# A change to a kernel

A Trainium2 kernel in raw Bass for eight cores. Each change is traced through the code before it is run; then its result is given, and at the end why.

## The inputs

From the reference program:

~~~python
D_MODEL = 1024
BATCH = 8
SEQ = 2048
DEPTH = 1
DEC_BATCH = 128
DEC_SEQ = 4
PAST_LEN = 16384
PAGE_SIZE = 128
N_META = 16
POOL_WIDTH = D_MODEL // 2
POOL_WINDOWS = (2, 4, 8, 16)
POOL_GROUPS = len(POOL_WINDOWS)
POOL_GROUP_DIM = POOL_WIDTH // POOL_GROUPS
POOL_BUF = max(POOL_WINDOWS) - 1
GLA_HEADS = 4
GLA_WIDTH = D_MODEL // 2
GLA_DV = GLA_WIDTH // GLA_HEADS
GLA_DK = GLA_DV // 2
GLA_KW = GLA_HEADS * GLA_DK
GLA_GATE_RANK = 16
GLA_TAU = 16.0
GLA_CHUNK = 64
D_FF = -(-8 * D_MODEL // (3 * 256)) * 256
EPS = 1e-6
_IN_SIZES = (POOL_WIDTH, GLA_KW, GLA_KW, GLA_WIDTH, GLA_WIDTH, GLA_GATE_RANK, D_MODEL, D_MODEL)
IN_DIM = sum(_IN_SIZES)
IN_SPLIT_IDX = tuple(int(s) for s in np.cumsum(_IN_SIZES)[:-1])
kernel_name = 'hybrid_pool_gla_gated_decoder_step'
def setup_inputs(seed: int = 0) -> dict:
    key = jax.random.key(seed)
    ks = jax.random.split(key, 20)
    f32 = jnp.float32
    nrm = lambda k, s, sc: jax.random.normal(k, s, f32) * sc
    return {
        'x_prompt': nrm(ks[0], (BATCH, SEQ, D_MODEL), 1.0),
        'x_sample': nrm(ks[1], (DEC_BATCH, DEC_SEQ, D_MODEL), 1.0),
        'state_pool': nrm(ks[2], (DEPTH, DEC_BATCH, POOL_BUF, POOL_WIDTH), 1.0),
        'state_gla': nrm(ks[3], (DEPTH, DEC_BATCH, GLA_HEADS, GLA_DK, GLA_DV), 1.0),
        'meta_tokens': nrm(ks[4], (N_META, D_MODEL), 1.0),
        'g_mix': 1.0 + nrm(ks[5], (DEPTH, D_MODEL), 0.05),
        'w_in': nrm(ks[6], (DEPTH, D_MODEL, IN_DIM), D_MODEL ** -0.5),
        'w_gk_up': nrm(ks[7], (DEPTH, GLA_GATE_RANK, GLA_KW), GLA_GATE_RANK ** -0.5),
        'b_gk': nrm(ks[8], (DEPTH, GLA_KW), 0.01),
        'w_pool_group': nrm(ks[9], (DEPTH, POOL_GROUPS, POOL_GROUP_DIM, POOL_GROUP_DIM), POOL_GROUP_DIM ** -0.5),
        'pool_scale': 1.0 + nrm(ks[10], (DEPTH, POOL_WIDTH), 0.1),
        'w_pool_proj': nrm(ks[11], (DEPTH, POOL_WIDTH, D_MODEL), POOL_WIDTH ** -0.5),
        'g_gla_norm': 1.0 + nrm(ks[12], (DEPTH, GLA_DV), 0.05),
        'w_gla_proj': nrm(ks[13], (DEPTH, GLA_WIDTH, D_MODEL), GLA_WIDTH ** -0.5),
        'w_out': nrm(ks[14], (DEPTH, D_MODEL, D_MODEL), D_MODEL ** -0.5),
        'g_ffn': 1.0 + nrm(ks[15], (DEPTH, D_MODEL), 0.05),
        'w_ffn_in': nrm(ks[16], (DEPTH, D_MODEL, 2 * D_FF), D_MODEL ** -0.5),
        'w_ffn_out': nrm(ks[17], (DEPTH, D_FF, D_MODEL), D_FF ** -0.5),
        'g_final': 1.0 + nrm(ks[18], (D_MODEL,), 0.05),
    }
~~~

## The kernel

This version passes the check below. Parts that the changes do not touch are left out, as marked.

~~~python
import numpy as np
from contextlib import ExitStack
import concourse.bass as bass
import concourse.mybir as mybir
from concourse.bass_utils import run_bass_kernel_spmd
F32 = mybir.dt.float32
BF16 = mybir.dt.bfloat16
AF = mybir.ActivationFunctionType
ALU = mybir.AluOpType
AX = mybir.AxisListType
D = 1024
NH = 4
DK = 64
DV = 128
DFF = 2816
EPS = 1e-6
SR = 80
NS = 64
PT = 1024
MC = PT + SR
SC = PT
MG = PT + NS
FF_GROUPS = [(0, 6), (6, 8), (14, 8)]
NRING = 4
NX = 3
C_ID = 0
C_MA = 128
C_MAS = 256
C_SEG = 336
C_D0 = 354
C_D0S = 866
C_GN = 946
C_GK = 1074
C_BG = 1202
C_PS = 1204
C_NB = 1208
NCS = 1210
BLK = {'S': (SC, SR), 'T': (SC, NS), 'A': (0, 512), 'B': (512, 512), 'X': (0, 364), 'Y': (364, 364), 'Z': (728, 360)}
UNITS = {0: ['S', 0, 1, 2, 3, 4, 5, 6, 7], 1: [0, 1, 2, 3, 4, 5, 6, 7]}
COLS = {0: ['X', 'Y', 'Z'], 1: ['A', 'B']}
def ucol(u):
    return (SC, SR, 8) if u == 'S' else (u * 128, 128, u)
def mcol(u):
    return (SC, NS, 8) if u == 'S' else (u * 128, 128, u)
def units_in(p, blk):
    c0, n = BLK[blk]
    return [u for u in UNITS[p] if mcol(u)[0] < c0 + n and mcol(u)[0] + mcol(u)[1] > c0]
def blocks_of(p, u):
    return [b for b in COLS[p] if u in units_in(p, b)]
# ... lines 50 to 64 left out
    c[:, C_D0:C_D0 + 512] = d0
    d0s = np.ones(SR, np.float32)
    d0s[0:NS:4] = 0.0
    d0s[NS] = 0.0
    c[:, C_D0S:C_D0S + SR] = d0s
    return c
def slab_list():
    out = []
    for p in range(2):
        first = [('a', 0), ('a', 3), ('a', 2), ('a', 1), ('ssb', 0)] if p == 0 else [('a', 3), ('a', 0), ('a', 2), ('a', 1)]
        out += [(p, k, x) for k, x in first + [('a', j) for j in range(4, 12)]]
        out += [(p, k, x) for k, x in [('f', 0), ('f', 1), ('f', 2), ('g', 0), ('g', 1)] + [('f', j) for j in range(3, 15)]]
    return out
SLABS = slab_list()
def plan():
    out = []
    add = out.append
    ring = {'sent': 1, 'limit': 1, 'next': 0, 'done': set()}
    sg = {'i': 0, 'held': [None, None]}
    def send():
        while ring['sent'] < min(len(SLABS), ring['limit']):
            j = ring['sent']
            if j >= NRING and j - NRING not in ring['done']:
                break
            add(('slab', j))
            ring['sent'] += 1
    def take(p, kind, x):
        send()
        j = ring['next']
        ring['next'] += 1
        assert SLABS[j] == (p, kind, x) and j < ring['sent'], (SLABS[j], p, kind, x)
        return j
    def drop(j):
        ring['done'].add(j)
        send()
    def stage(freed):
        sg['i'] ^= 1
        before, sg['held'][sg['i']] = sg['held'][sg['i']], freed
        return sg['i'], before
    def put(step):
        add(step)
        if step[0] == 'sB' and step[2] == 'S':
            drop(step[3])
    def spread(dense, side, t0, t1):
        acc, k = 0.0, 0
        for cost in dense:
            acc += cost
            want = max(0, min(len(side), int(len(side) * (acc - t0) / (t1 - t0))))
            while k < want:
                put(side[k])
                k += 1
        while k < len(side):
            put(side[k])
            k += 1
    def gk(p, blk, ci):
        s0 = stage(('scan', p, blk, 0))
        s1 = stage(('scan', p, blk, 1))
        add(('gk', p, blk, ci, s0, s1))
    late_gate = []
    def flush():
        while late_gate:
            add(late_gate.pop(0))
    def gate(p, kind, half, js, jw, blks):
        for blk in blks:
            n = BLK[blk][1]
            for j in range(4):
                key = (p, kind, half, blk, j)
                s = stage(('mg',) + key)
                add(('g1', key, js, s))
                flush()
                yield 1.73 * n / 512
                add(('g2', key, jw))
                late_gate.append(('gm', key, s[0]))
                yield 0.87 * n / 512
# ... lines 139 to 145 left out
    for p in range(2):
        has_s = p == 0
        units, cols = UNITS[p], COLS[p]
        if has_s:
# ... lines 150 to 195 left out
            drop(jv)
            ju = take(0, 'a', 3)
            ring['limit'] = len(SLABS)
            send()
            add(('negb',))
            for g in range(4):
                add(('u', 0, 'S', g, ju))
            for g in range(4):
                add(('swin', g))
            for g in range(3):
                add(('u', 0, 'A', g, ju))
                add(('win', 0, 'A', g))
            add(('u', 0, 'A', 3, ju))
            add(('zr', 0, 'S'))
            add(('u', 0, 'B', 0, ju))
            gk(0, 'S', 0)
            add(('zr', 0, 'A'))
            add(('win', 0, 'A', 3))
            add(('u', 0, 'B', 1, ju))
# ... lines 215 to 258 left out
            drop(jv)
            add(('pbp',))
            jo = take(1, 'a', 2)
            for u in units:
                add(('og', p, u, jo, stage(('G2', p, u))))
        drop(jo)
        jq = take(p, 'a', 1)
        if has_s:
            jss = take(0, 'ssb', 0)
            for j in range(4):
                add(('qk', 0, 'S', j, jq))
        for j in range(4):
            add(('qk', p, 'A', j, jq))
        add(('rot', 6))
        side = [('sA', p, units[0])]
        nU = len(units)
        for t in range(nU + 2):
            if t + 1 < nU:
                side.append(('sA', p, units[t + 1]))
# ... lines 278 to 283 left out
            if 1 <= t <= nU:
                side.append(('sD', p, units[t - 1]))
            if t < nU:
                side.append(('sR', p, units[t]))
        held = {}
        def dense():
            for j in range(4):
                add(('qk', p, 'B', j, jq))
                yield 1.73
                for b in (['A'] if has_s else ['A', 'B']):
                    add(('pm', p, b, j))
                yield 0.44
            drop(jq)
            if has_s:
                for g in range(4):
                    add(('pm', 0, 'T', g))
                yield 0.2
            j0 = take(p, 'a', 4)
            jp = take(p, 'a', 5)
            if has_s:
                for i, cost in enumerate(gate(p, 'a', 0, j0, jp, cols[:1])):
                    if i < 5:
                        add(('winl', i))
                    yield cost
                add(('gf',))
                flush()
                for g in range(4):
                    add(('pm', 0, 'B', g))
                    yield 0.22
                yield from gate(p, 'a', 0, j0, jp, cols[1:])
            else:
                yield from gate(p, 'a', 0, j0, jp, cols)
            drop(j0)
            j1 = take(p, 'a', 6)
            yield from gate(p, 'a', 1, j1, jp, cols)
            drop(j1)
            drop(jp)
            held['b0'] = take(p, 'a', 7)
            held['w'] = take(p, 'a', 8)
            held['b1'] = take(p, 'a', 9)
            if has_s:
                yield from gate(p, 'b', 0, held['b0'], held['w'], cols[:2])
            else:
                yield from gate(p, 'b', 0, held['b0'], held['w'], cols[:1])
                yield from gate(p, 'b', 1, held['b1'], held['w'], cols[:1])
        spread(dense(), side, 2.0, 58.0 if has_s else 61.0)
# ... lines 330 to 341 left out
        j0 = take(p, 'a', 10)
        j1 = take(p, 'a', 11)
# ... lines 344 to 370 left out
        def tick():
            ticks['n'] += 1
            if ticks['n'] % 4 == 0 and side:
                s = side.pop(0)
                add(s)
# ... lines 376 to 379 left out
            def ffn(blk, sub, n, js):
                for j in range(n):
                    key = (p, gi, sub + j, blk)
                    s = stage(('act',) + key)
                    if len(js) == 2:
                        add(('fg', key, js[0], j * 128, s))
                        add(('fu', key, js[1], j * 128, s[0]))
                    else:
                        add(('fg', key, js[0], j * 128, s))
                        add(('fu', key, js[0], 256 + j * 128, s[0]))
                    tick()
# ... lines 391 to 474 left out
class Events:
    def __init__(self, nc, es, known):
        self.nc, self.es, self.known = nc, es, known
        self.sems, self.n, self.told = {}, {}, {}
    def up(self, sem, *key, by=1):
        if sem not in self.sems:
            self.sems[sem] = self.es.enter_context(self.nc.semaphore(sem))
            self.n[sem] = 0
        self.n[sem] += by
        self.told[key] = (sem, self.n[sem])
        return self.sems[sem], by
    def at(self, *key):
        sem, n = self.known.get(key, ('none', 1)) if self.known is not None else ('none', 1)
        if self.known and sem == 'none':
            raise KeyError(key)
        if sem not in self.sems:
            self.sems[sem] = self.es.enter_context(self.nc.semaphore(sem))
            self.n[sem] = 0
        return self.sems[sem], n
def build_program():
    counted, _ = emit(None)
    return emit(counted)[1]
def emit(known):
# ... lines 498 to 500 left out
    up, at = ev.up, ev.at
    def din(name, shape):
        return nc.dram_tensor(name, list(shape), F32, kind="ExternalInput").ap()
    def dout(name, shape):
        return nc.dram_tensor(name, list(shape), F32, kind="ExternalOutput").ap()
# ... lines 506 to 512 left out
    w_pg = din("w_pool_group", [128, 512])
# ... lines 514 to 519 left out
    y_s = dout("y_s", [64, D])
    pbp = dout("pbp", [128, 4, 15])
    gsp = dout("gsp", [128, 2, 128])
    pbs = dout("pbs", [128, 2, 608])
    gss = dout("gss", [128, 16, 2, 128])
    def sb(name, shape, dt=F32):
        return es.enter_context(nc.sbuf_tensor(name, list(shape), dt))
    xres = sb("xres", [128, 9, D])
    hT = sb("hT", [128, 8, MC], BF16)
    R1 = sb("R1", [128, 8960], BF16)
    R2 = sb("R2", [128, 8960], BF16)
    R3 = sb("R3", [128, 9216], BF16)
    R4 = sb("R4", [128, 8960], BF16)
    qeZ = sb("qeZ", [128, 4, MC], BF16)
    ring = [sb(f"ring{i}", [128, 4096], BF16) for i in range(NRING)]
    wz = sb("wz", [128, 256], BF16)
    cs = sb("cs", [128, NCS])
    ident_b = sb("ident_b", [128, 128], BF16)
    gmix_bc = sb("gmix_bc", [128, D])
    gffn_bc = sb("gffn_bc", [128, D])
    gfin_bc = sb("gfin_bc", [128, D])
    wpg_b = sb("wpg_b", [128, 512], BF16)
    stat = sb("stat", [128, 9 * 8])
    gst = sb("gst", [128, 3 * 8])
    negh = sb("negh", [128, 8])
    Ehist = sb("Ehist", [128, 4, 15])
    sgt = [sb(f"sgt{i}", [128, 528]) for i in range(2)]
    attm = [sb(f"attm{i}", [128, 4, 128], BF16) for i in range(2)]
    keS = sb("keS", [128, 256], BF16)
    ofb = [sb(f"ofb{i}", [128, 512], BF16) for i in range(2)]
    Sf = sb("Sf", [128, 2, 128])
# ... lines 551 to 556 left out
    banks = [es.enter_context(nc.psum_tensor(f"ps{i}", [128, 512], F32)) for i in range(8)]
    def f32v(r, off, n):
        return r[:, off // 2:off // 2 + 2 * n].bitcast(F32)
    def bfv(r, off, n):
        return r[:, off // 2:off // 2 + n]
    gn_bc = cs[:, C_GN:C_GN + 128]
    pscale_c = cs[:, C_PS:C_PS + 4]
    wgk_s = cs[:, C_GK:C_GK + 128]
    actb = bfv(R1, 0, 8 * MG).rearrange("p (a n) -> p a n", a=8)
    hb1 = [bfv(R1, k * 2048, 1024) for k in range(8)]
    keT = bfv(R1, 0, 2 * MC).rearrange("p (a n) -> p a n", a=2)
    wtmp = [f32v(R1, i * 2176, 544) for i in range(2)]
    cumb = [f32v(R1, 12672, 1024), f32v(R2, 12288, 1024)]
    Eb = f32v(R2, 0, 4 * 1055).rearrange("p (g n) -> p g n", g=4)
    merged = bfv(R2, 0, 8 * MG).rearrange("p (a n) -> p a n", a=8)
    xst = [f32v(R2, k * 4096, 1024) for k in range(NX)]
    keTM = bfv(R1, 12672, 8 * 256).rearrange("p (u n) -> p u n", u=8)
    prepS = [f32v(R4, 17152, 2 * SR), f32v(R1, 16768, 2 * SR)]
    prepA = [f32v(R4, 8960 + i * 4096, 1024) for i in range(2)]
    prepB = [f32v(R1, 4480 + i * 4096, 1024) for i in range(2)]
    pooled = bfv(R4, 0, 4 * MG).rearrange("p (g n) -> p g n", g=4)
    ofT = bfv(R4, 8960, 4 * MG).rearrange("p (h n) -> p h n", h=4)
    junk = bfv(R4, 0, 1024)
    Sall = f32v(R4, 0, 4096)
    hb0 = [bfv(R3, 9216 + k * 2048, 1024) for k in range(4)]
    vTM = bfv(R3, 0, 9 * 512).rearrange("p (u n) -> p u n", u=9)
# ... lines 583 to 589 left out
    def w8(j):
        return ring[j % NRING][:, :].rearrange("p (k n) -> p k n", k=8)
    def w4(j):
        return ring[j % NRING][:, :].rearrange("p (k n) -> p k n", k=4)
    def prep_bufs(blk):
        return [x.rearrange("p (c n) -> p c n", c=2) for x in {'S': prepS, 'A': prepA, 'B': prepB}[blk]]
    def cum_of(ci, n):
        return cumb[ci][:, 0:2 * n].rearrange("p (c n) -> p c n", c=2)
    def dec_of(p, u):
        return decS[:, :, 16:17] if u == 'S' else dec[p][:, :, u:u + 1]
    def dec_before(p, u):
        return dec_of(0, 7) if (p, u) == (1, 0) else dec_of(p, 'S' if u == 0 else u - 1)
    def unit_before(p, u, n=1):
        i = UNITS[p].index(u) - n
        return (p, UNITS[p][i]) if i >= 0 else ((0, UNITS[0][i]) if p else None)
# ... lines 605 to 607 left out
    def tensor_engine(e):
        held = [None] * 8
        rot = {'n': 8, 'i': 0}
        seen = set()
        def bank(key, freed, b=None):
            if b is None:
                rot['i'] = (rot['i'] + 1) % rot['n']
                b = rot['i']
            if held[b] is not None:
                e.wait_ge(*at(*held[b]))
            held[b] = freed
            bank_of[key] = b
            return banks[b]
        def slab(j, key):
            slab_last[j] = key
            if j not in seen:
                seen.add(j)
                if j > 0:
                    e.wait_ge(*at('slab', j))
        def once(*key):
            if key not in seen:
                seen.add(key)
                return True
            return False
        def feature(key, freed, wk, src, blk, K=8):
            c0, n = BLK[blk]
            out = bank(key, freed)[:, 0:n]
            for k in range(K):
                ins = e.matmul(out, lhsT=wk(k), rhs=src[:, k, c0:c0 + n], start=(k == 0), stop=(k == K - 1))
            return ins
        def token(key, freed, rk, src, u, K=8, n=512):
            c0, r, us = ucol(u) if key[0] == 'v' else mcol(u)
            out = bank(key, freed)[0:r, 0:n]
            for k in range(K):
                ins = e.matmul(out, lhsT=src[:, k, c0:c0 + r], rhs=rk(k), start=(k == 0), stop=(k == K - 1))
            return ins
        def sample(key, freed, r0, r1, src, K, n=512):
            out = bank(key, freed)
            for k in range(K):
                for hf, rk in enumerate((r0, r1)):
                    ins = e.matmul(out[64 * hf:64 * hf + 64, 0:n], lhsT=src[:, k, SC:SC + NS], rhs=rk(k),
                                   start=(k == 0), stop=(k == K - 1))
            return ins
        for s in steps:
# ... lines 652 to 720 left out
            elif what == 'gk':
                p, blk, ci = s[1:4]
                n = BLK[blk][1]
                if once('d_cs'):
                    e.wait_ge(*at('d_cs'))
                e.wait_ge(*at('zrE', p, blk))
                for c in range(2):
# ... lines 728 to 739 left out
            elif what == 'qk':
                p, blk, c, j = s[1:]
                slab(j, ('qk', p, blk, c))
                ins = feature(('qk', p, blk, c), ('qkE', p, blk, c), lambda k: w8(j)[:, k, c * 128:(c + 1) * 128], hT,
                              'T' if blk == 'S' and c < 2 else blk)
                ins.then_inc(*up('qk_mm', 'qk', p, blk, c))
            elif what == 'rot':
                rot['n'] = s[1]
                rot['i'] %= s[1]
            elif what == 'pm':
                p, blk, g = s[1:]
                c0, n = BLK[blk]
                if once('d_wpg'):
                    e.wait_ge(*at('d_wpg'))
                e.wait_ge(*at('pooled', p, blk, g))
                out = bank(('pm', p, blk, g), ('pmE', p, blk, g))
                ins = e.matmul(out[:, 0:n], lhsT=wpg_b[:, g * 128:(g + 1) * 128], rhs=pooled[:, g, c0:c0 + n], start=True, stop=True)
                ins.then_inc(*up('pool_mm', 'pm', p, blk, g))
            elif what == 'sA':
                p, u = s[1:]
                c0, r, us = ucol(u)
                blk = 'S' if u == 'S' else 'AB'[u // 4]
                if once('qkE', p, blk):
                    for c in range(4):
                        e.wait_ge(*at('qkE', p, blk, c))
                out = bank(('sc', p, u), ('am', p, u))
                n = mcol(u)[1]
# ... lines 767 to 828 left out
                key, j = s[1:3]
                p, kind, half, blk, c = key
                slab(j, ('g1',) + key)
                ins = feature(('g1',) + key, ('tanh',) + key, lambda k: w8(j)[:, k, c * 128:(c + 1) * 128], hT, blk)
                ins.then_inc(*up('gate_mm', 'g1', *key))
            elif what == 'g2':
                key, j = s[1:3]
                p, kind, half, blk, c = key
                oc = half * 4 + c
                slab(j, ('g2',) + key)
                if kind == 'a':
                    for b in {'X': ['A'], 'Y': ['A', 'B'], 'Z': ['B', 'T'], 'A': ['A'], 'B': ['B']}[blk]:
                        if once('pmE', p, b):
                            e.wait_ge(*at('pmE', p, b, 3))
                else:
                    for u in units_in(p, blk):
                        if once('ofT', p, u):
                            e.wait_ge(*at('ofT', p, u))
                            if u == 'S':
                                e.wait_ge(*at('ofTS'))
                ins = feature(('g2',) + key, ('mg',) + key, lambda k: w4(j)[:, k, oc * 128:(oc + 1) * 128],
                              pooled if kind == 'a' else ofT, blk, K=4)
                ins.then_inc(*up('branch_mm', 'g2', *key))
            elif what == 'o':
                p, u, half, j = s[1:]
                slab(j, ('op', p, u, half))
                for blk in blocks_of(p, u):
                    if once('merged', p, blk):
                        e.wait_ge(*at('mg', p, 'b', 0, blk, 3))
                        e.wait_ge(*at('mg', p, 'b', 1, blk, 3))
                ins = token(('op', p, u, half), ('x2', p, u, half), lambda k: w8(j)[:, k, :], merged, u)
                ins.then_inc(*up('outproj_mm', 'op', p, u, half))
            elif what == 'oS':
                j0, j1 = s[1:]
# ... lines 863 to 909 left out
    def scalar_engine(e):
        def ps(*key):
            return banks[bank_of[key]]
        def square(dst, src, r, us, *key):
            e.activation(out=dst[0:r, :], in_=src, func=AF.Square, scale=1.0 / 32.0,
                         accum_out=stat[0:r, us * 8:us * 8 + 1]).then_inc(*up('sumsq', 'sq', *key))
        sq_last = {'key': None}
        for s in steps:
            what = s[0]
            if what == 'setup':
                e.wait_ge(*at('negh'))
                e.activation(out=stat[0:1, 7:8], in_=negh[0:1, 0:1], func=AF.Square, scale=1.0, bias=0.0)
                e.wait_ge(*at('gmb'))
                e.activation(out=gmix_bc[:, 512:1024], in_=ps('gmb', 1)[:, :], func=AF.Copy).then_inc(*up('gain_hi', 'gmixhi'))
            elif what == 'n1s':
                i = s[1]
# ... lines 926 to 931 left out
            elif what == 'nT':
# ... lines 933 to 937 left out
                e.activation(out=hT[:, :, c0:c0 + r], in_=bb.rearrange("p (c n) -> p c n", c=8)[:, :, 0:r],
                             func=AF.Copy).then_inc(*up('norm_out', 'hT', 0, u))
            elif what == 'u':
                p, blk, g = s[1:4]
                e.wait_ge(*at('u', p, blk, g))
                if blk == 'S':
                    e.activation(out=Eb[:, g, 15:31], in_=ps('u', p, blk, g)[:, NS:SR], func=AF.Copy).then_inc(*up('u_out', 'uM', g))
                    e.activation(out=sqb[:, g * NS:(g + 1) * NS], in_=ps('u', p, blk, g)[:, 0:NS],
                                 func=AF.Copy).then_inc(*up('u_out', 'uE', p, blk, g))
                    continue
                e0 = 31 if blk == 'A' else 543
                if p == 1 and blk == 'A':
                    if g == 0:
                        e.wait_ge(*at('n1a', 1, 7))
                        e.wait_ge(*at('exps', 1, 'A'))
                    e.activation(out=Eb[:, g, 16:31], in_=Ehist[:, g, :], func=AF.Copy).then_inc(*up('u_out', 'uH', g))
                e.activation(out=Eb[:, g, e0:e0 + 512], in_=ps('u', p, blk, g)[:, 0:512],
                             func=AF.Copy).then_inc(*up('u_out', 'uE', p, blk, g))
                if blk == 'B':
                    e.wait_ge(*at('uE', p, blk, g))
                    if p == 1:
                        e.wait_ge(*at('uH', g))
                    e.activation(out=Ehist[:, g, :], in_=Eb[:, g, 1040:1055], func=AF.Copy).then_inc(*up('u_out', 'uT', p, g))
            elif what == 'v':
                p, u = s[1:3]
                if p == 1:
                    us = ucol(u)[2]
                    e.wait_ge(*at('v', p, u))
                    e.activation(out=vTM[:, us, :], in_=ps('v', p, u)[:, :], func=AF.Copy).then_inc(*up('v_out_act', 'vE', p, u))
            elif what == 'zr':
                p, blk = s[1:]
# ... lines 969 to 971 left out
                if before:
                    e.wait_ge(*at('gk', *before))
                e.activation(out=zrT[:, 0:n], in_=ps('zr', p, blk)[:, 0:n], func=AF.Copy).then_inc(*up('rank_out', 'zrE', p, blk))
            elif what == 'gk':
                p, blk, ci, *sg = s[1:]
# ... lines 977 to 985 left out
                for c in range(2):
                    e.wait_ge(*at('gexp', p, blk, c))
                    e.activation(out=sgt[sg[c][0]][:, 0:n], in_=sgt[sg[c][0]][:, 0:n], func=AF.Ln, scale=1.0,
                                 bias=1.0).then_inc(*up('decay_ln', 'gln', p, blk, c))
            elif what == 'exps':
                p, blk, ci = s[1:]
                n = BLK[blk][1]
                eT, eiT = prep_bufs(blk)
                e.wait_ge(*at('scan', p, blk, 1))
                if (p, blk) == (1, 'A'):
                    e.wait_ge(*at('stored', 6))
                    e.wait_ge(*at('stored', 7))
                e.activation(out=eT, in_=cum_of(ci, n), func=AF.Exp, scale=-1.0 / 16.0).then_inc(*up('decay_e', 'eT', p, blk))
                e.activation(out=eiT, in_=cum_of(ci, n), func=AF.Exp, scale=1.0 / 16.0).then_inc(*up('decay_e', 'exps', p, blk))
            elif what == 'og':
                p, u, j, (si, before) = s[1:]
                e.wait_ge(*at('og', p, u))
                if before:
                    e.wait_ge(*at(*before))
                n = 256 if u == 'S' else 512
                e.activation(out=sgt[si][:, 0:n], in_=ps('og', p, u)[:, 0:n], func=AF.Silu).then_inc(*up('og_out', 'ogE', p, u))
            elif what == 'pm':
                p, blk, g = s[1:]
                c0, n = BLK[blk]
                e.wait_ge(*at('pm', p, blk, g))
                e.activation(out=pooled[:, g, c0:c0 + n], in_=ps('pm', p, blk, g)[:, 0:n], func=AF.Copy,
                             scale=pscale_c[:, g:g + 1]).then_inc(*up('pool_out', 'pmE', p, blk, g))
            elif what == 'sA':
                p, u = s[1:]
                if u in ('S', 0, 1):
                    r = ucol(u)[1]
                    e.wait_ge(*at('kT', p, u))
                    kt = keS if u == 'S' else keTM[:, u, :]
                    e.activation(out=kt[0:r, :], in_=ps('kT', p, u)[:].bitcast(BF16)[0:r, 0:256],
                                 func=AF.Copy).then_inc(*up('k_out', 'kE', p, u))
            elif what == 'sB':
                p, u = s[1:3]
# ... lines 1023 to 1027 left out
                for c in range(2):
                    e.activation(out=Sb[(i + p) % 2][:, c, :], in_=Sf[:, c, :], func=AF.Copy,
                                 scale=dec_of(p, u)[:, c, :]).then_inc(*up('state_b', 'Sb', p, u))
                if u == 'S':
                    e.wait_ge(*at('o', 0, 'S'))
                    e.wait_ge(*at('swin', 3))
                    e.activation(out=sqb[:, 0:4 * NS], in_=ps('o', 0, 'S')[:, 0:4 * NS], func=AF.Copy).then_inc(*up('sample_o', 'oTs'))
            elif what == 'sR':
                p, u = s[1:]
# ... lines 1037 to 1041 left out
                src = ps('oS') if u == 'S' else ps('o', p, u)
                e.activation(out=sqb[:, 0:n], in_=src[:, 0:n], func=AF.Square, scale=DV ** -0.5).then_inc(*up('head_sq', 'hsq', p, u))
            elif what == 'g1':
                key, j, (si, before) = s[1:]
                n = BLK[key[3]][1]
                e.wait_ge(*at('g1', *key))
                if before:
                    e.wait_ge(*at(*before))
                e.activation(out=sgt[si][:, 0:n], in_=ps('g1', *key)[:, 0:n], func=AF.Tanh, scale=0.5).then_inc(*up('gate_out', 'tanh', *key))
            elif what == 'n2s':
                p, u = s[1:]
# ... lines 1053 to 1058 left out
            elif what == 'smp2':
                c = s[1]
                e.wait_ge(*at('smpA', c))
                for s2 in range(2):
                    for c2 in range(2):
                        x = Sall[:, c * 512 + (s2 * 2 + c2) * 128:c * 512 + (s2 * 2 + c2 + 1) * 128]
                        e.activation(out=x, in_=x, func=AF.Copy,
                                     scale=decS[:, c2, 2 * c + s2:2 * c + s2 + 1]).then_inc(*up('sample_st', 'smpD', c))
            elif what == 'gsp':
                e.wait_ge(*at('red', 1, 7))
                for c in range(2):
                    e.activation(out=sqb[:, c * 128:(c + 1) * 128], in_=Sf[:, c, :], func=AF.Copy,
                                 scale=dec_of(1, 7)[:, c, :]).then_inc(*up('state_last', 'gspE'))
            elif what == 'pfs':
                k = s[1]
# ... lines 1074 to 1077 left out
            elif what == 'fg':
# ... lines 1079 to 1081 left out
                if before:
                    e.wait_ge(*at(*before))
                e.activation(out=sgt[si][:, 0:n], in_=ps('fg', *key)[:, 0:n], func=AF.Silu).then_inc(*up('silu', 'silu', *key))
            elif what == 'fs':
                p, u = s[1:]
# ... lines 1087 to 1106 left out
            elif what == 'fw':
                yb = xg[:, 640:1024]
                e.wait_ge(*at('last_r'))
                e.wait_ge(*at('xg', 2))
                e.activation(out=yb, in_=yb, func=AF.Copy, scale=stat[:, 16:17]).then_inc(*up('last_y', 'yb'))
    def vector_engine(e):
        def ps(*key):
            return banks[bank_of[key]]
        def sums(p, blk, g, wt, freed):
# ... lines 1116 to 1118 left out
            E = Eb[:, g, e0:e0 + n]
# ... lines 1120 to 1138 left out
            e.scalar_tensor_tensor(out=pooled[:, g, c0:c0 + 512], in0=ws[:, o:o + 512], scalar=1.0 / w,
                                   in1=E[:, 15:527], op0=ALU.mult, op1=ALU.subtract).then_inc(*up('pooled', 'pooled', p, blk, g))
            yield
        def scaled(x, dst, g_bc, r, us, *key):
            e.wait_ge(*at('rstd', *key))
            return e.scalar_tensor_tensor(out=dst[0:r, :], in0=x, scalar=stat[0:r, us * 8 + 2:us * 8 + 3], in1=g_bc[0:r, :],
                                          op0=ALU.mult, op1=ALU.mult)
# ... lines 1146 to 1149 left out
        for s in steps:
# ... lines 1151 to 1292 left out
            elif what == 'gm':
# ... lines 1294 to 1298 left out
                if (kind, half, blk, c) == ('a', 0, COLS[p][0], 0):
                    e.wait_ge(*at('pooled', p, 'B', 2 if p == 0 else 3))
                if p == 0 and (kind, half, blk, c) == ('a', 0, 'Y', 0):
                    e.wait_ge(*at('pooled', 0, 'B', 3))
                e.wait_ge(*at('tanh', *key))
                e.wait_ge(*at('g2', *key))
                py = ps('g2', *key)[:, 0:n]
                if kind == 'a':
                    e.scalar_tensor_tensor(out=mg, in0=sg, scalar=1.0, in1=py, op0=ALU.add, op1=ALU.mult).then_inc(*up('merge', 'mg', *key))
                else:
                    e.scalar_tensor_tensor(out=sg, in0=sg, scalar=1.0, in1=py, op0=ALU.add, op1=ALU.mult).then_inc(*up('merge', 'mgb', *key))
                    e.wait_ge(*at('mgb', *key))
                    e.tensor_tensor(out=mg, in0=mg, in1=sg, op=ALU.add).then_inc(*up('merge', 'mg', *key))
            elif what == 'o':
                p, u, half, j = s[1:]
                c0, r, us = mcol(u)
                xh = xres[0:r, us, half * 512:(half + 1) * 512]
                e.wait_ge(*at('op', p, u, half))
                e.scalar_tensor_tensor(out=xh, in0=ps('op', p, u, half)[0:r, :], scalar=0.5, in1=xh, op0=ALU.mult,
                                       op1=ALU.add).then_inc(*up('resid', 'x2', p, u, half))
                x_last[u, half] = ('x2', p, u, half)
            elif what == 'oS':
# ... lines 1321 to 1331 left out
            elif what in ('smp1', 'smp2'):
# ... lines 1333 to 1335 left out
                if c < 8:
                    for s2 in range(2):
                        if c >= 2:
                            e.wait_ge(*at('smp', c - 2))
                        e.tensor_scalar(out=kdm[c % 2][0:SR, s2, :], in0=keS[0:SR, :], scalar1=cs[0:SR, C_SEG + 2 * c + s2:C_SEG + 2 * c + s2 + 1],
                                        scalar2=None, op0=ALU.mult).then_inc(*up('sample_k', 'smp1', c))
                if what == 'smp2':
                    c = s[1]
# ... lines 1344 to 1350 left out
            elif what == 'fu':
# ... lines 1352 to 1360 left out
                e.tensor_tensor(out=actb[:, f, c0:c0 + n], in0=ps('fu', *key)[:, 0:n], in1=sgt[si][:, 0:n],
                                op=ALU.mult).then_inc(*up('act', 'act', *key))
            elif what == 'dn':
                key, n, j = s[1:]
                p, gi, half, u, n0 = key
                c0, r, us = mcol(u)
                xh = xres[0:r, us, half * 512 + n0:half * 512 + n0 + n]
                e.wait_ge(*at(*x_last[u, half]))
                e.wait_ge(*at('dn', *key))
                e.tensor_tensor(out=xh, in0=xh, in1=ps('dn', *key)[0:r, 0:n], op=ALU.add).then_inc(*up('resid', 'xd', *key))
# ... lines 1371 to 1388 left out
            elif what == 'fq':
# ... lines 1390 to 1392 left out
                e.tensor_tensor(out=xg[:, c0:c0 + n], in0=xres[:, 7, c0:c0 + n], in1=gfin_bc[:, c0:c0 + n],
                                op=ALU.mult).then_inc(*up('last_g', 'xg', k))
            elif what == 'fw':
                ya = xg[:, 0:640]
                e.wait_ge(*at('last_r'))
                e.wait_ge(*at('xg', 2))
                e.tensor_scalar(out=ya, in0=ya, scalar1=stat[:, 16:17], scalar2=None, op0=ALU.mult).then_inc(*up('last_g', 'ya'))
    def gpsimd_engine(e):
        def power(col, n, r, *key):
            a, b, c = col[0:r, 0:n], col[0:r, n:2 * n], col[0:r, 0:n]
            if n == 1:
                b, c = col[0:r, 1:2], col[0:r, 2:3]
            e.tensor_scalar(out=b, in0=a, scalar1=EPS, scalar2=None, op0=ALU.add).then_inc(*up('eps', 'eps', *key))
            e.wait_ge(*at('eps', *key))
            e.tensor_tensor(out=c, in0=b, in1=negh[0:r, 0:n], op=ALU.pow).then_inc(*up('rstd', 'rstd', *key))
        def sample_power(kind):
            e.wait_ge(*at('other', kind))
            e.tensor_scalar(out=stat[:, 65:66], in0=stat[:, 64:65], scalar1=stat[:, 67:68], scalar2=EPS, op0=ALU.add,
                            op1=ALU.add).then_inc(*up('eps', 'eps', kind, 0, 'S'))
            e.wait_ge(*at('eps', kind, 0, 'S'))
            e.tensor_tensor(out=stat[:, 66:67], in0=stat[:, 65:66], in1=negh[:, 0:1], op=ALU.pow).then_inc(*up('rstd', 'rstd', kind, 0, 'S'))
        for s in steps:
            what = s[0]
# ... lines 1416 to 1425 left out
            elif what == 'slab':
# ... lines 1427 to 1431 left out
                if j >= NRING:
                    e.wait_ge(*at(*slab_last.get(j - NRING, ('none',))))
                e.dma_start(out=dst, in_=src).then_inc(*up(f'd_ring{j % NRING}', 'slab', j, by=16))
            elif what == 'consts':
                if s[1] == 3:
                    e.dma_start(out=cs[:, 128:C_NB], in_=cst[:, 128:C_NB]).then_inc(*up('d_cs', 'd_cs', by=16))
                elif s[1] == 4:
                    e.dma_start(out=gfin_bc[:, 0:608], in_=hist[:, 0, :]).then_inc(*up('d_hist', 'd_hist', 0, by=16))
                    e.dma_start(out=gffn_bc[:, 0:608], in_=hist[:, 1, :]).then_inc(*up('d_hist', 'd_hist', by=16))
                    e.dma_start(out=wz[:, :], in_=w_z[:, :]).then_inc(*up('d_wz', 'd_wz', by=16))
                else:
                    e.dma_start(out=wpg_b[:, :], in_=w_pg[:, :]).then_inc(*up('d_wpg', 'd_wpg', by=16))
            elif what == 'n1s':
                u = UNITS[0][s[1]]
                c0, r, us = ucol(u)
                if s[1] == 0:
                    e.wait_ge(*at('negh'))
                e.wait_ge(*at('sq', 'n1', 0, u))
                power(stat[:, us * 8:us * 8 + 8], 1, r, 'n1', 0, u)
            elif what == 'swin':
                g = s[1]
# ... lines 1453 to 1455 left out
                E = xe[g]
# ... lines 1457 to 1471 left out
                    bi = 1 - bi
                    sh *= 2
                m4 = ta[1 - bi][:, :, 0:4]
                e.wait_ge(*at('sw', g, g))
                e.tensor_scalar(out=m4, in0=ta[bi][:, :, 0:4], scalar1=1.0 / w, scalar2=None, op0=ALU.mult).then_inc(*up('sample_win', 'sm', g))
                e.wait_ge(*at('sm', g))
                e.tensor_tensor(out=pooled[:, g, SC:SC + NS].rearrange("p (s t) -> p s t", s=16), in0=m4, in1=E[:, :, 15:19],
                                op=ALU.subtract).then_inc(*up('sample_win', 'swin', g))
                ev.told['pooled', 0, 'T', g] = ev.told['swin', g]
            elif what == 'og' and s[1] == 0:
                p, u, j, (si, before) = s[1:]
                us = ucol(u)[2]
                nh = 2 if u == 'S' else 4
                if u == 'S':
                    e.wait_ge(*at('d_cs'))
                e.wait_ge(*at('ogE', p, u))
                e.tensor_tensor(out=G2[:, us, 0:nh * 128].rearrange("p (h v) -> p h v", h=nh),
                                in0=sgt[si][:, 0:nh * 128].rearrange("p (h v) -> p h v", h=nh),
                                in1=gn_bc.unsqueeze(1).to_broadcast([128, nh, 128]), op=ALU.mult).then_inc(*up('gain2_p', 'G2', p, u))
            elif what == 'sB' and s[2] == 'S':
                e.wait_ge(*at('kE', 0, 'S'))
                e.tensor_scalar(out=kdm[0][0:SR, 0, :], in0=keS[0:SR, :], scalar1=cs[0:SR, C_SEG + 16:C_SEG + 17], scalar2=None,
                                op0=ALU.mult).then_inc(*up('meta_k', 'kl'))
            elif what == 'sR':
                p, u = s[1:]
# ... lines 1497 to 1530 left out
    def sync_engine(e):
        turn = {'n': 0, 'held': [None] * 4}
        def transpose(out, in_, *key):
            turn['n'] = (turn['n'] + 1) % 4
            q = turn['n']
            if turn['held'][q]:
                e.wait_ge(*at(*turn['held'][q]))
            turn['held'][q] = key
            e.dma_start(out=out, in_=in_, transpose=True).then_inc(*up(f'd_tr{q}', *key, by=16))
        def exchange(kind):
            e.wait_ge(*at('sq', kind, 0, 'S'))
            if kind == 'fin':
                e.wait_ge(*at('rstd', 'n2', 0, 'S'))
            e.dma_start(out=stat[0:64, 67:68], in_=stat[64:128, 64:65]).then_inc(*up('d_other', 'other', kind, 0, by=16))
            e.dma_start(out=stat[64:128, 67:68], in_=stat[0:64, 64:65]).then_inc(*up('d_other', 'other', kind, by=16))
        def sample_gains(g, i):
            for hf in range(2):
                e.dma_start(out=gS[64 * hf:64 * hf + 64, :],
                            in_=g[0:1, 512 * hf:512 * hf + 512].partition_broadcast(64)).then_inc(*up('d_gS', 'gS', i, by=16))
        for s in steps:
# ... lines 1551 to 1588 left out
            elif what == 'gf':
                e.wait_ge(*at('pbs'))
                e.wait_ge(*at('swin', 3))
                e.wait_ge(*at('pooled', 0, 'B', 3))
                e.dma_start(out=gffn_bc[:, :], in_=g_ffn.partition_broadcast(128)).then_inc(*up('d_gf', 'gf', 0, by=16))
                e.dma_start(out=gfin_bc[:, :], in_=g_fin.partition_broadcast(128)).then_inc(*up('d_gf', 'gf', by=16))
# ... lines 1595 to 1599 left out
            elif what == 'sin':
                e.wait_ge(*at('g2', 0, 'b', 1, 'Z', 3))
                for i in range(2):
                    e.dma_start(out=Sall[:, i * 2048:(i + 1) * 2048],
# ... lines 1604 to 1660 left out
        for key in [('pbs',), ('pbp',), ('gsp',), ('stored', 6), ('stored', 7), ('yd', 0, 'S'), ('yd', 0, 7), ('d_ya',), ('d_yb',)]:
# ... lines 1662 to 1671 left out
_CONSTS = None
def kernel(x_prompt, x_sample, state_pool, state_gla, meta_tokens, g_mix, w_in, w_gk_up, b_gk,
# ... lines 1674 to 1676 left out
    if _CONSTS is None:
        _CONSTS = _build_consts()
# ... lines 1679 to 1682 left out
    def tile_k(w):
        k = w.shape[0] // 128
        return w.reshape(k, 128, w.shape[1]).transpose(1, 0, 2).reshape(128, k * w.shape[1])
# ... lines 1686 to 1700 left out
        for half in range(2):
            (fl if nf == 8 else f2).append(tile_k(w_fo[f0 * 128:(f0 + nf) * 128, half * 512:(half + 1) * 512]))
    wgk2 = np.zeros((2, 2, 32, 128), np.float32)
    wgk2[:, :, 0:16] = f(w_gk_up)[0].reshape(16, 2, 128).transpose(1, 0, 2)[:, None]
    wgk2 = wgk2.reshape(128, 128)
    wz2 = np.zeros((128, 8, 32), np.float32)
    wz2[:, :, 0:16] = tile_k(w_in[:, 2048:2064]).reshape(128, 8, 16)
    wz2 = wz2.reshape(128, 256)
    shared = {
        "g_mix": f(g_mix).reshape(1, D), "g_ffn": f(g_ffn).reshape(1, D), "g_final": f(g_final).reshape(1, D),
        "w_pool_group": np.ascontiguousarray(f(w_pool_group)[0].transpose(1, 0, 2)).reshape(128, 512),
        "w_z": wz2, "w_a": w_a, "w_f": np.stack(fl, 0), "w_f2": np.stack(f2, 0),
        "consts": np.concatenate([_CONSTS, np.broadcast_to(f(g_gla_norm).reshape(1, 128), (128, 128)), wgk2, f(b_gk).reshape(2, 128).T,
                                  f(pool_scale).reshape(4, 128).T], 1).astype(np.float32),
    }
    in_maps = []
    for c in range(8):
        m = dict(shared)
        m["xp"] = x_prompt[c]
        m["xm"] = np.concatenate([x_sample[16 * c:16 * (c + 1)].reshape(NS, D), f(meta_tokens)], 0)
# ... lines 1721 to 1728 left out
    R = res.results
# ... lines 1730 to 1739 left out
~~~

## The check

Each version is built for the chip and then run in the instruction-level simulator with its race detector on. The run must end, and the outputs must be finite and agree with the reference within bounds. A version can fail by a data race, a semaphore race, a deadlock, NaN or inf, wrong values, a read of memory that it has not written, or a refusal by the build. The simulator fills memory that was never written with NaN and refuses most reads of bytes that still belong to an earlier tile.

## Change 1, to the kernel above

~~~diff
--- before.py
+++ after.py
@@ -71,8 +71,8 @@
 def slab_list():
     out = []
     for p in range(2):
-        first = [('a', 0), ('a', 3), ('a', 2), ('a', 1), ('ssb', 0)] if p == 0 else [('a', 3), ('a', 0), ('a', 2), ('a', 1)]
-        out += [(p, k, x) for k, x in first + [('a', j) for j in range(4, 12)]]
+        first = [('a', 0), ('a', 3), ('a', 2), ('a', 1), ('ssb', 0), ('a', 5)] if p == 0 else [('a', 3), ('a', 0), ('a', 2), ('a', 1)]
+        out += [(p, k, x) for k, x in first + [('a', j) for j in (4, 6, 7, 8, 9, 10, 11)]]
         out += [(p, k, x) for k, x in [('f', 0), ('f', 1), ('f', 2), ('g', 0), ('g', 1)] + [('f', j) for j in range(3, 15)]]
     return out
 SLABS = slab_list()
@@ -202,6 +202,7 @@
                 add(('u', 0, 'S', g, ju))
             for g in range(4):
                 add(('swin', g))
+            add(('wps',))
             for g in range(3):
                 add(('u', 0, 'A', g, ju))
                 add(('win', 0, 'A', g))
@@ -265,6 +266,7 @@
         jq = take(p, 'a', 1)
         if has_s:
             jss = take(0, 'ssb', 0)
+            jp = take(0, 'a', 5)
             for j in range(4):
                 add(('qk', 0, 'S', j, jq))
         for j in range(4):
@@ -290,34 +292,28 @@
             for j in range(4):
                 add(('qk', p, 'B', j, jq))
                 yield 1.73
-                for b in (['A'] if has_s else ['A', 'B']):
-                    add(('pm', p, b, j))
-                yield 0.44
+                if has_s:
+                    for half in range(2):
+                        add(('wp', j, half, jp))
+                    yield 0.44
             drop(jq)
             if has_s:
-                for g in range(4):
-                    add(('pm', 0, 'T', g))
-                yield 0.2
+                drop(jp)
             j0 = take(p, 'a', 4)
-            jp = take(p, 'a', 5)
             if has_s:
-                for i, cost in enumerate(gate(p, 'a', 0, j0, jp, cols[:1])):
+                for i, cost in enumerate(gate(p, 'a', 0, j0, None, cols[:1])):
                     if i < 5:
                         add(('winl', i))
                     yield cost
                 add(('gf',))
                 flush()
-                for g in range(4):
-                    add(('pm', 0, 'B', g))
-                    yield 0.22
-                yield from gate(p, 'a', 0, j0, jp, cols[1:])
+                yield from gate(p, 'a', 0, j0, None, cols[1:])
             else:
-                yield from gate(p, 'a', 0, j0, jp, cols)
+                yield from gate(p, 'a', 0, j0, None, cols)
             drop(j0)
             j1 = take(p, 'a', 6)
-            yield from gate(p, 'a', 1, j1, jp, cols)
+            yield from gate(p, 'a', 1, j1, None, cols)
             drop(j1)
-            drop(jp)
             held['b0'] = take(p, 'a', 7)
             held['w'] = take(p, 'a', 8)
             held['b1'] = take(p, 'a', 9)
@@ -526,10 +522,11 @@
         return es.enter_context(nc.sbuf_tensor(name, list(shape), dt))
     xres = sb("xres", [128, 9, D])
     hT = sb("hT", [128, 8, MC], BF16)
-    R1 = sb("R1", [128, 8960], BF16)
-    R2 = sb("R2", [128, 8960], BF16)
+    R1 = sb("R1", [128, 8704], BF16)
+    R2 = sb("R2", [128, 8704], BF16)
     R3 = sb("R3", [128, 9216], BF16)
-    R4 = sb("R4", [128, 8960], BF16)
+    R4 = sb("R4", [128, 8896], BF16)
+    wprime = sb("wprime", [128, 4, 1024], BF16)
     qeZ = sb("qeZ", [128, 4, MC], BF16)
     ring = [sb(f"ring{i}", [128, 4096], BF16) for i in range(NRING)]
     wz = sb("wz", [128, 256], BF16)
@@ -538,7 +535,6 @@
     gmix_bc = sb("gmix_bc", [128, D])
     gffn_bc = sb("gffn_bc", [128, D])
     gfin_bc = sb("gfin_bc", [128, D])
-    wpg_b = sb("wpg_b", [128, 512], BF16)
     stat = sb("stat", [128, 9 * 8])
     gst = sb("gst", [128, 3 * 8])
     negh = sb("negh", [128, 8])
@@ -570,6 +566,8 @@
     Eb = f32v(R2, 0, 4 * 1055).rearrange("p (g n) -> p g n", g=4)
     merged = bfv(R2, 0, 8 * MG).rearrange("p (a n) -> p a n", a=8)
     xst = [f32v(R2, k * 4096, 1024) for k in range(NX)]
+    wg_f = f32v(R1, 4480, 512)
+    wg_s = attm[0]
     keTM = bfv(R1, 12672, 8 * 256).rearrange("p (u n) -> p u n", u=8)
     prepS = [f32v(R4, 17152, 2 * SR), f32v(R1, 16768, 2 * SR)]
     prepA = [f32v(R4, 8960 + i * 4096, 1024) for i in range(2)]
@@ -746,15 +744,13 @@
             elif what == 'rot':
                 rot['n'] = s[1]
                 rot['i'] %= s[1]
-            elif what == 'pm':
-                p, blk, g = s[1:]
-                c0, n = BLK[blk]
-                if once('d_wpg'):
-                    e.wait_ge(*at('d_wpg'))
-                e.wait_ge(*at('pooled', p, blk, g))
-                out = bank(('pm', p, blk, g), ('pmE', p, blk, g))
-                ins = e.matmul(out[:, 0:n], lhsT=wpg_b[:, g * 128:(g + 1) * 128], rhs=pooled[:, g, c0:c0 + n], start=True, stop=True)
-                ins.then_inc(*up('pool_mm', 'pm', p, blk, g))
+            elif what == 'wp':
+                g, half, j = s[1:]
+                slab(j, ('wp', g, half))
+                e.wait_ge(*at('wps'))
+                ins = e.matmul(bank(('wp', g, half), ('wpE', g, half))[:, :], lhsT=wg_s[:, g, :],
+                               rhs=w4(j)[:, g, half * 512:(half + 1) * 512], start=True, stop=True)
+                ins.then_inc(*up('pool_w', 'wp', g, half))
             elif what == 'sA':
                 p, u = s[1:]
                 c0, r, us = ucol(u)
@@ -835,18 +831,21 @@
                 key, j = s[1:3]
                 p, kind, half, blk, c = key
                 oc = half * 4 + c
-                slab(j, ('g2',) + key)
                 if kind == 'a':
+                    if once('wpE'):
+                        e.wait_ge(*at('wpE', 3, 1))
                     for b in {'X': ['A'], 'Y': ['A', 'B'], 'Z': ['B', 'T'], 'A': ['A'], 'B': ['B']}[blk]:
-                        if once('pmE', p, b):
-                            e.wait_ge(*at('pmE', p, b, 3))
-                else:
+                        if once('pooled', p, b):
+                            e.wait_ge(*at('pooled', p, b, 3))
+                else:
+                    slab(j, ('g2',) + key)
                     for u in units_in(p, blk):
                         if once('ofT', p, u):
                             e.wait_ge(*at('ofT', p, u))
                             if u == 'S':
                                 e.wait_ge(*at('ofTS'))
-                ins = feature(('g2',) + key, ('mg',) + key, lambda k: w4(j)[:, k, oc * 128:(oc + 1) * 128],
+                ins = feature(('g2',) + key, ('mg',) + key,
+                              lambda k: (wprime if kind == 'a' else w4(j))[:, k, oc * 128:(oc + 1) * 128],
                               pooled if kind == 'a' else ofT, blk, K=4)
                 ins.then_inc(*up('branch_mm', 'g2', *key))
             elif what == 'o':
@@ -992,6 +991,8 @@
                 n = BLK[blk][1]
                 eT, eiT = prep_bufs(blk)
                 e.wait_ge(*at('scan', p, blk, 1))
+                if (p, blk) == (0, 'B'):
+                    e.wait_ge(*at('wps'))
                 if (p, blk) == (1, 'A'):
                     e.wait_ge(*at('stored', 6))
                     e.wait_ge(*at('stored', 7))
@@ -1004,12 +1005,11 @@
                     e.wait_ge(*at(*before))
                 n = 256 if u == 'S' else 512
                 e.activation(out=sgt[si][:, 0:n], in_=ps('og', p, u)[:, 0:n], func=AF.Silu).then_inc(*up('og_out', 'ogE', p, u))
-            elif what == 'pm':
-                p, blk, g = s[1:]
-                c0, n = BLK[blk]
-                e.wait_ge(*at('pm', p, blk, g))
-                e.activation(out=pooled[:, g, c0:c0 + n], in_=ps('pm', p, blk, g)[:, 0:n], func=AF.Copy,
-                             scale=pscale_c[:, g:g + 1]).then_inc(*up('pool_out', 'pmE', p, blk, g))
+            elif what == 'wp':
+                g, half, j = s[1:]
+                e.wait_ge(*at('wp', g, half))
+                e.activation(out=wprime[:, g, half * 512:(half + 1) * 512], in_=ps('wp', g, half)[:, :],
+                             func=AF.Copy).then_inc(*up('pool_wo', 'wpE', g, half))
             elif what == 'sA':
                 p, u = s[1:]
                 if u in ('S', 0, 1):
@@ -1440,7 +1440,7 @@
                     e.dma_start(out=gffn_bc[:, 0:608], in_=hist[:, 1, :]).then_inc(*up('d_hist', 'd_hist', by=16))
                     e.dma_start(out=wz[:, :], in_=w_z[:, :]).then_inc(*up('d_wz', 'd_wz', by=16))
                 else:
-                    e.dma_start(out=wpg_b[:, :], in_=w_pg[:, :]).then_inc(*up('d_wpg', 'd_wpg', by=16))
+                    e.dma_start(out=wg_f, in_=w_pg[:, :]).then_inc(*up('d_wpg', 'd_wpg', by=16))
             elif what == 'n1s':
                 u = UNITS[0][s[1]]
                 c0, r, us = ucol(u)
@@ -1478,6 +1478,11 @@
                 e.tensor_tensor(out=pooled[:, g, SC:SC + NS].rearrange("p (s t) -> p s t", s=16), in0=m4, in1=E[:, :, 15:19],
                                 op=ALU.subtract).then_inc(*up('sample_win', 'swin', g))
                 ev.told['pooled', 0, 'T', g] = ev.told['swin', g]
+            elif what == 'wps':
+                e.wait_ge(*at('d_cs'))
+                e.wait_ge(*at('d_wpg'))
+                e.tensor_tensor(out=wg_s[:, :, :], in0=wg_f.rearrange("p (g c) -> p g c", g=4),
+                                in1=pscale_c.unsqueeze(2).to_broadcast([128, 4, 128]), op=ALU.mult).then_inc(*up('pool_ws', 'wps'))
             elif what == 'og' and s[1] == 0:
                 p, u, j, (si, before) = s[1:]
                 us = ucol(u)[2]
@@ -1708,7 +1713,7 @@
     wz2 = wz2.reshape(128, 256)
     shared = {
         "g_mix": f(g_mix).reshape(1, D), "g_ffn": f(g_ffn).reshape(1, D), "g_final": f(g_final).reshape(1, D),
-        "w_pool_group": np.ascontiguousarray(f(w_pool_group)[0].transpose(1, 0, 2)).reshape(128, 512),
+        "w_pool_group": np.ascontiguousarray(f(w_pool_group)[0].transpose(2, 0, 1)).reshape(128, 512),
         "w_z": wz2, "w_a": w_a, "w_f": np.stack(fl, 0), "w_f2": np.stack(f2, 0),
         "consts": np.concatenate([_CONSTS, np.broadcast_to(f(g_gla_norm).reshape(1, 128), (128, 128)), wgk2, f(b_gk).reshape(2, 128).T,
                                   f(pool_scale).reshape(4, 128).T], 1).astype(np.float32),
~~~

### Trace

1. The hunks, in order.
 - `slab_list`: in pass 0, slab ('a', 5) moves to sixth place and then 4, 6, ... 11 follow. In pass 1, ('a', 5) is gone.
 - `plan`: `wps` is added after the `swin` steps. `jp = take(0, 'a', 5)` moves up to before the pass-0 `qk` 'S' steps.
 - `dense`: the `pm` steps go. In pass 0, eight `wp` steps (j 0..3, half 0..1) come in between the `qk` 'B' steps, followed by `drop(jp)`. `gate` of kind 'a' gets `None` as its weight slab.
 - Buffers: R1 and R2 shrink to 8704 elements, R4 to 8896. `wprime` [128,4,1024] BF16 is new, `wpg_b` is removed.
 - Views: `wg_f` is 512 floats at byte 4480 of R1. `wg_s` is `attm[0]`.
 - TensorE: `pm` becomes `wp`, and `g2` of kind 'a' reads `wprime` and waits for `wpE` and `pooled`.
 - ScalarE: `exps` (0,'B') waits for `wps`. The `pm` evacuation becomes `wpE`.
 - GpSimd: the DMA targets `wg_f`, and `wps` is computed.
 - Host: `transpose(1, 0, 2)` becomes `transpose(2, 0, 1)`.

2. Is the folded product the right one? The host array becomes (out c, group, in d), so `wg_s` holds w[g][d][c] with c on partitions. `pscale_c.unsqueeze(2)` scales by (c, g). The matmul gives sum over c of w[g][d][c]·scale[c,g]·wproj[g·128+c, n], with d on output partitions. `wprime[:, g, ...]` is then contracted with `pooled[:, g, ...]` over d. This equals the old grouped product, scale and projection.

3. Does the slab order match? Pass 0 takes a0, a3, a2, a1, ssb, a5, a4, a6, a7, ...; the list has a1 at 3, ssb at 4, a5 at 5, a4 at 6 and a6 at 7. Slab 5 needs slab 1 (`ju`) done, 6 needs 2 (`jo`), 7 needs 3 (`jq`), and 8 needs `ssb`, dropped on `sB` 'S'. The printed drops cover `jo` and `jq` before those takes. Pass 1 has no a5 and no take of it. `slab('wp', ...)` sets `slab_last[5]` to ('wp', 3, 1), whose key `up('pool_w', 'wp', g, half)` exists.

4. Do the shrunk regions hold their printed views? R1 and R2 have 17408 bytes, R4 has 17792. `actb` and `merged` take 8·1088·2 = 17408. `Eb` takes 16880. `prepS[1]` ends at 16768+640 = 17408, and `prepS[0]` at 17152+640 = 17792. `ofT` ends at 8960+8704 = 17664. All fit. Further views in lines 583 to 589 are left out. Net growth is 8192−512−512−128−1024 = 6016 bytes; the total cannot be formed because lines 551 to 556 are left out.

5. Who else touches `wg_f`, bytes 4480 to 6528 of R1? `keT` ends at 4416 and `wtmp` at 4352. `prepB[0]` starts at 4480, and its first writer, `exps` (0,'B'), now waits `at('wps')`, which is the read of `wg_f`. `hb1` also overlaps, and its uses are in left-out lines. The write is a plain F32 DMA and `wps` waits for `d_wpg` and `d_cs`. Operands are SBUF only, which GpSimd can access.

6. Does `g2` see finished inputs? `at('wpE', 3, 1)` on the single semaphore `pool_wo` covers all eight ScalarE evacuations, which go in queue order. The pooled waits name ('pooled', p, b, 3); 'T' is given by `ev.told['pooled', 0, 'T', g]`. Pass 1 rereads `wprime`, which nothing printed rewrites. The `pmE` waits printed in the diff are removed together with their producers.

7. Is `attm[0]` free while the `wp` steps read it? `wps` fills it, and the last reader is `wp` (3, 1). Side steps are interleaved with `dense` by `spread(dense(), side, 2.0, 58.0 if has_s else 61.0)`, and the first is `('sA', p, units[0])`, unit 'S'. The `sA` matmul takes a bank whose freeing event is `('am', p, u)`: the scores are masked out of PSUM into the four-head BF16 pair `attm`. Where the side steps fall has to be counted.

8. Count of the interleaving. `side` has 9 units; `sA`, `sD` and `sR` give 27 entries, and an `sB` per unit (9) must be among the left-out lines 278 to 283, so at least 36.
 - First trip: `qk` B 0, acc 1.73, want 0. Then `wp` 0 (both halves), acc 2.17, want int(36·0.17/56) = 0.
 - Second trip: `qk` B 1, acc 3.90, want int(36·1.90/56) = 1. `sA` 'S' is emitted here, before `wp` 1.
 - After `wp` 1, acc 4.34, want 1 with 36 entries. Third trip: `qk` B 2, acc 6.07, want int(36·4.07/56) = 2. The second entry is `('sA', p, units[1])`, unit 0, before `wp` 2.
 - Last trip: `qk` B 3 brings acc to 8.24, want 4; then `wp` 3.
 A longer `side` only moves these earlier.

9. So the TensorE queue runs `wp` 0, `qk` B 1, `sA` S, `wp` 1, `qk` B 2, `sA` 0, `wp` 2, `qk` B 3, more side steps, `wp` 3. The two `sA` steps belong to consecutive units, and `attm` has two buffers. The vector lines that choose the index are left out, but two consecutive units in a two-buffer rotation take both: `attm[0]` is written either for 'S' or for unit 0, that is, before `wp` 1 or before `wp` 2 in the queue at the latest.

10. What could hold that vector write back until `wp` 3 has read? The diff adds no wait to the vector engine, and neither `wp` nor `wpE` is awaited there in any changed line. The `am` write needs the score matmul, which precedes the later `wp` matmuls in the TensorE queue, so it can be released while they are still to run.

11. And the other direction: does TensorE wait for `am` before a later `wp`? `wp` waits only for its slab, for `wps` and for the freeing event of its own bank. With `rot` 6, `bank` advances to the next bank, so the `wp` immediately after an `sA` does not get that `sA`'s score bank and its `am` wait. Two engines therefore touch the same SBUF bytes unordered. The Trainium skill, in the architecture overview, states that engines run in parallel and synchronise only through semaphores, and that unsynchronised access to the same memory is a hazard.

12. Could the bytes be disjoint? `wg_s[:, g, :]` reads all 128 partitions and all 128 columns for each g. The mask result for 'S' or unit 0 lies in the same [128,4,128] tile and starts in the same partitions. They overlap. Where a bank reuse does order `am` ahead of a late `wp`, `wprime` for that group is built from masked scores, which is wrong data too.

13. Weighing. Fold, slab order, region sizes and the `prepB` guard hold as printed. The fault is the reuse of `attm[0]` for `wg_s` while `sA` steps are interleaved with `wp`: a write-after-read with no semaphore. The detector would meet it before any output comparison; wrong values in the pool branch would come second. The forecast is a data race on `attm[0]` between the vector engine's mask write and a `wp` matmul.

Verdict before the run: it fails with a data race (chance of passing: 8 in 100).

### Result

The version failed with a data race.

~~~text
RaceCondition: Single-core race (core 0)
WRITE(attm0) without proper synchronization with prior op READ(attm0) which is PE instruction #473, but this WRITE is only synchronized with PE instructions through #469.
Prior Instruction I-616 :  PE Matmult out=[dt.float32@ps1_set:[[512, 128], [1, 512]]] in=[dt.bfloat16@ring1_set+1536:[[4096, 128], [1, 512]], dt.bfloat16@attm0_set+128:[[512, 128], [1, 128]]] start_tensor_calc=True stop_tensor_calc=True tile_size=(128, 128) tile_position=(0, 0)  update:S[pool_w]++1
Current Instruction I-7150 : DVE TensorTensor out=[dt.bfloat16@attm0_set:[[512, 64], [128, 4], [1, 64]]] in=[dt.float32@ps4_set:[[512, 64], [128, 4], [1, 64]], dt.float32@cs_set+256:[[1210, 64], [0, 4], [1, 64]]] op=AluOpType.mult  update:S[att]++1
~~~

## Trying a fix

Steps 9 to 11 found it. The DVE mask write I-7150 for unit 'S' is ordered only through PE #469; PE #473 (I-616) is `wp` (1, 1), by `attm0`+128 and `ring1`+1536. If all eight `wp` precede the first `sA`, its completion covers them without extra space.

~~~diff
--- before.py
+++ after.py
@@ -273,4 +273,8 @@
             add(('qk', p, 'A', j, jq))
         add(('rot', 6))
+        if has_s:
+            for j in range(4):
+                for half in range(2):
+                    add(('wp', j, half, jp))
         side = [('sA', p, units[0])]
         nU = len(units)
@@ -294,6 +298,4 @@
                 yield 1.73
                 if has_s:
-                    for half in range(2):
-                        add(('wp', j, half, jp))
                     yield 0.44
             drop(jq)
~~~

All eight `wp` reads of `attm[0]` now stand before `sA` 'S' in the TensorE queue, so the mask write that waits for its scores follows them. Slab 5 is already taken, and `drop(jp)` and the `yield 0.44` stay, so slab order and side-step placement are unchanged. No space is added. What remains is a fault the first one hid: a left-out reader or writer of `pooled`, or rounding of `wprime`. A pass is likely. Chance of passing: 82 in 100.

The patched version passed the check.

The run confirms that placing all eight `wp` before the first `sA` removes the race and exposes no other fault; it was not run on a chip. This cures the fault: no `wp` stands after an `sA` any more, so the mask write's wait for its scores covers every `wp` read of `attm[0]`. The vector lines with that wait are left out; the message's order "through #469" and the pass agree with it. The kept `yield 0.44` now counts a cost with no step behind it, and so leaves the side steps where they were among the `qk` 'B' steps.

## Why change 1 failed

The deciding rule is in the Trainium skill's architecture overview: engines run in parallel and only semaphores order them. A wait on a TensorE result also covers what stands earlier in that engine's queue, as the message's count "through" an instruction shows, but nothing that stands later.

Before the change the pool weights had their own buffer, `wpg_b`, which the mask never wrote.

A chip would be harmed: `wp` can read masked scores as weights and spoil `wprime`.

The trace in hindsight. The forecast was right. Step 8 decided it, with steps 9 to 11. Step 8's total of at least 36 side entries rested on a guess about `sB` in left-out lines, and step 9's two-buffer rotation on left-out vector lines. The result settles step 9's open choice: 'S' writes `attm[0]`. It also fits step 11: scores in `ps4` and `wp` 1 half 1 in `ps1` agree with a six-bank rotation if `kT` took the bank between. Step 12's wrong data was not run to an output. The patched version passed with `wg_s` still in `attm[0]`, so the order of the steps was the fault, not the sharing as such.

To carry over. When a change borrows a buffer as scratch for a step interleaved with other work, place the borrowed reads in the emitted order against that buffer's next writer, and find the wait that holds the writer back.
